# Splitting the last expert's final down-projection and scatter into three column pieces

A Trainium2 kernel in raw Bass, reviewed for correctness before it was run.

## The reference

~~~python
import jax, jax.numpy as jnp
from jax import lax
import numpy as np
D_MODEL = 1024
BATCH = 1
SEQ = 256
DEPTH = 2
CONV_WIDTH = 512
CONV_HEADS = 8
CONV_HEAD_DIM = CONV_WIDTH // CONV_HEADS
CONV_K = 3
GMLP_WIDTH = 512
GMLP_HEADS = 4
GMLP_HEAD_DIM = GMLP_WIDTH // GMLP_HEADS
CHUNK = 128
MIX_WIDTH = CONV_WIDTH + GMLP_WIDTH
IN_PROJ_WIDTH = 3 * CONV_WIDTH + 2 * GMLP_WIDTH
D_FF_DENSE = 2816
N_EXPERTS = 8
TOP_K = 2
D_FF_EXPERT = 3584
N_DENSE = (DEPTH + 1) // 2
N_MOE = DEPTH // 2
ALPHA = (2 * DEPTH) ** 0.25
BETA = (8 * DEPTH) ** -0.25
LN_EPS = 1e-5
RMS_EPS = 1e-6
kernel_name = "hybrid_conv_sgu_moe_deepnorm"
def layer_norm(x, g, b):
    xf = x.astype(jnp.float32)
    mu = jnp.mean(xf, axis=-1, keepdims=True)
    var = jnp.mean(jnp.square(xf - mu), axis=-1, keepdims=True)
    return ((xf - mu) * lax.rsqrt(var + LN_EPS)).astype(x.dtype) * g + b
def head_rms_norm(y, n_heads, head_dim):
    bsz, s, _ = y.shape
    yf = y.astype(jnp.float32).reshape(bsz, s, n_heads, head_dim)
    yf = yf * lax.rsqrt(jnp.mean(jnp.square(yf), axis=-1, keepdims=True) + RMS_EPS)
    return yf.reshape(bsz, s, n_heads * head_dim).astype(y.dtype)
def causal_short_conv(h, w):
    hp = jnp.pad(h, ((0, 0), (CONV_K - 1, 0), (0, 0)))
    return w[0] * hp[:, :-2] + w[1] * hp[:, 1:-1] + w[2] * hp[:, 2:]
def chunked_spatial_gating(u, v, v_g, v_b, w_s, b_s):
    bsz, s, _ = v.shape
    v = layer_norm(v, v_g, v_b)
    v = v.reshape(bsz, s // CHUNK, CHUNK, GMLP_HEADS, GMLP_HEAD_DIM)
    causal = jnp.tril(jnp.ones((CHUNK, CHUNK), dtype=bool))
    w_causal = jnp.where(causal, w_s, jnp.zeros_like(w_s))
    z = jnp.einsum("hts,bnshd->bnthd", w_causal, v) + b_s.T[None, None, :, :, None]
    return u * z.reshape(bsz, s, GMLP_WIDTH)
def hybrid_mixer(x, w_in, conv_w, v_g, v_b, w_s, b_s, out_g, w_out):
    proj = x @ w_in
    b_gate, c_gate, h, u, v = jnp.split(
        proj, [CONV_WIDTH, 2 * CONV_WIDTH, 3 * CONV_WIDTH, 3 * CONV_WIDTH + GMLP_WIDTH], axis=-1)
    y_conv = b_gate * causal_short_conv(c_gate * h, conv_w)
    y_sg = chunked_spatial_gating(jax.nn.gelu(u, approximate=False), jax.nn.gelu(v, approximate=False),
                                  v_g, v_b, w_s, b_s)
    y = jnp.concatenate([head_rms_norm(y_conv, CONV_HEADS, CONV_HEAD_DIM),
                         head_rms_norm(y_sg, GMLP_HEADS, GMLP_HEAD_DIM)], axis=-1) * out_g
    return y @ w_out
def swiglu(x, wg, wu, wd):
    return (jax.nn.silu(x @ wg) * (x @ wu)) @ wd
def moe_swiglu(x, w_router, we_gate, we_up, we_down):
    logits = (x @ w_router).astype(jnp.float32)
    top_vals, top_idx = lax.top_k(logits, TOP_K)
    gates = jax.nn.softmax(top_vals, axis=-1)
    combine = jnp.einsum("bske,bsk->bse", jax.nn.one_hot(top_idx, N_EXPERTS, dtype=jnp.float32), gates)
    combine = combine.astype(x.dtype)
    out = jnp.zeros_like(x)
    for e in range(N_EXPERTS):
        out = out + combine[..., e:e + 1] * swiglu(x, we_gate[e], we_up[e], we_down[e])
    return out
def setup_inputs(seed: int = 0) -> dict:
    key = jax.random.key(seed)
    ks = jax.random.split(key, 24)
    n = jax.random.normal
    f32 = jnp.float32
    return {
        "x": n(ks[0], (BATCH, SEQ, D_MODEL), f32),
        "w_in": n(ks[1], (DEPTH, D_MODEL, IN_PROJ_WIDTH), f32) * D_MODEL ** -0.5,
        "conv_w": n(ks[2], (DEPTH, CONV_K, CONV_WIDTH), f32) * CONV_K ** -0.5,
        "v_g": 1.0 + 0.01 * n(ks[3], (DEPTH, GMLP_WIDTH), f32),
        "v_b": 0.01 * n(ks[4], (DEPTH, GMLP_WIDTH), f32),
        "w_s": n(ks[5], (DEPTH, GMLP_HEADS, CHUNK, CHUNK), f32) * CHUNK ** -0.5,
        "b_s": 1.0 + 0.01 * n(ks[6], (DEPTH, GMLP_HEADS, CHUNK), f32),
        "out_g": 1.0 + 0.01 * n(ks[7], (DEPTH, MIX_WIDTH), f32),
        "w_out": n(ks[8], (DEPTH, MIX_WIDTH, D_MODEL), f32) * (BETA * MIX_WIDTH ** -0.5),
        "ln1_g": 1.0 + 0.01 * n(ks[9], (DEPTH, D_MODEL), f32),
        "ln1_b": 0.01 * n(ks[10], (DEPTH, D_MODEL), f32),
        "ln2_g": 1.0 + 0.01 * n(ks[11], (DEPTH, D_MODEL), f32),
        "ln2_b": 0.01 * n(ks[12], (DEPTH, D_MODEL), f32),
        "w_gate": n(ks[13], (N_DENSE, D_MODEL, D_FF_DENSE), f32) * D_MODEL ** -0.5,
        "w_up": n(ks[14], (N_DENSE, D_MODEL, D_FF_DENSE), f32) * D_MODEL ** -0.5,
        "w_down": n(ks[15], (N_DENSE, D_FF_DENSE, D_MODEL), f32) * (BETA * D_FF_DENSE ** -0.5),
        "w_router": n(ks[16], (N_MOE, D_MODEL, N_EXPERTS), f32) * D_MODEL ** -0.5,
        "we_gate": n(ks[17], (N_MOE, N_EXPERTS, D_MODEL, D_FF_EXPERT), f32) * D_MODEL ** -0.5,
        "we_up": n(ks[18], (N_MOE, N_EXPERTS, D_MODEL, D_FF_EXPERT), f32) * D_MODEL ** -0.5,
        "we_down": n(ks[19], (N_MOE, N_EXPERTS, D_FF_EXPERT, D_MODEL), f32) * (BETA * D_FF_EXPERT ** -0.5),
    }
def reference(x, w_in, conv_w, v_g, v_b, w_s, b_s, out_g, w_out, ln1_g, ln1_b, ln2_g, ln2_b,
              w_gate, w_up, w_down, w_router, we_gate, we_up, we_down):
    for i in range(DEPTH):
        mix = hybrid_mixer(x, w_in[i], conv_w[i], v_g[i], v_b[i], w_s[i], b_s[i], out_g[i], w_out[i])
        x = layer_norm(ALPHA * x + mix, ln1_g[i], ln1_b[i])
        if i % 2 == 0:
            ffn = swiglu(x, w_gate[i // 2], w_up[i // 2], w_down[i // 2])
        else:
            ffn = moe_swiglu(x, w_router[i // 2], we_gate[i // 2], we_up[i // 2], we_down[i // 2])
        x = layer_norm(ALPHA * x + ffn, ln2_g[i], ln2_b[i])
    return x
_drawn_inputs = setup_inputs
def setup_inputs(seed=0):
    import zlib
    import numpy as np
    out = dict(_drawn_inputs(seed))
    spreads = {}
    factors = {'v_g': 8.0,
     'v_b': 8.0,
     'b_s': 8.0,
     'out_g': 8.0,
     'ln1_g': 3.076,
     'ln1_b': 2.963,
     'ln2_g': 3.458,
     'ln2_b': 3.134}
    for name, (base, spread) in spreads.items():
        noise = np.random.default_rng([zlib.crc32(name.encode()), seed]).standard_normal(out[name].shape)
        drawn = base * np.exp(spread * noise) if base else spread * noise
        out[name] = __import__('jax').numpy.asarray(drawn.astype(out[name].dtype))
    for name, factor in factors.items():
        out[name] = (out[name] * factor).astype(out[name].dtype)
    return out
~~~

## The kernel before

This version passed the check below.

Parts that the change does not touch are left out, as marked.

~~~python
import concourse.bass as bass
from concourse import mybir
from contextlib import ExitStack
P = 128
BANK = 512
DEPTH = 2
ALPHA = (2 * DEPTH) ** 0.25
LN_EPS = 1e-5
RMS_EPS = 1e-6
TINY = 2.0 ** -126
TOP_K = 2
def hybrid_trunk_kernel(nc, x_in, w_in, conv_w, v_g, v_b, w_s, b_s, out_g, w_out, ln1_g, ln1_b, ln2_g, ln2_b,
                        w_gate, w_up, w_down, w_router, we_gate, we_up, we_down, out):
    f32 = mybir.dt.float32
    f32r = mybir.dt.float32r
    i32 = mybir.dt.int32
    ALU = mybir.AluOpType
    ACT = mybir.ActivationFunctionType
    X = mybir.AxisListType.X
    ds = bass.ds
    _, TOK, D = x_in.shape
    NT = TOK // P
    KD = D // P
    CW = conv_w.shape[2]
    TAPS = conv_w.shape[1]
    CB = CW // P
    GW = v_g.shape[1]
    HEADS = w_s.shape[1]
    E = we_gate.shape[1]
    FF_D = w_gate.shape[2]
    FF_E = we_gate.shape[3]
    CONV_HD = 64
    PIECE = 2048
    RING = 6
    PARTS = 4
    HALF = 2 * P
    COL = 512
    MIX = 2 * 5 + 4
    GROUPS = FF_D // HALF
    STEPS = FF_E // COL
    N_STEPS = E * STEPS
    E_PIECES = 6 * STEPS
    MOE_PIECES = 6 * N_STEPS
    DENSE_AT = MIX
    MIX1_AT = DENSE_AT + 3 * GROUPS
    MOE_AT = MIX1_AT + MIX
    assert FF_D % HALF == 0 and FF_E % COL == 0 and STEPS > 5
    FIRST = ((0, 0, 2), (0, 2, 4), (0, 4, 6), (0, 6, 8), (1, 0, 4), (1, 4, 8))
# ... lines 49 to 59 left out
    with ctx:
        def sb(name, shape, dt=f32):
            return ctx.enter_context(nc.sbuf_tensor(name, shape, dt))
        def sem(name):
            return ctx.enter_context(nc.semaphore(name))
# ... lines 65 to 79 left out
        N_CHAN = DEPTH * (TAPS * CB + KD) + KD
# ... lines 81 to 91 left out
        with ExitStack() as mixers:
            def early(name, shape):
                return mixers.enter_context(nc.sbuf_tensor(name, shape, f32))
# ... lines 95 to 105 left out
        slot_rows = nc.dram_tensor("slot_rows", [(E - 1) * P, D], f32, kind="Internal").ap()
        token_rows = nc.dram_tensor("token_rows", [TOK, D], f32, kind="Internal").ap()
# ... lines 108 to 139 left out
            a[:, :].rearrange("p (i k t) -> p i k t", i=2, k=KD) for a in (a_hi, a_lo)))
        first_hi_tokens, first_lo_tokens = (
            a[:, :].rearrange("p (i k t) -> p k i t", i=2, k=KD) for a in (a_hi, a_lo))
        h_hi, h_lo = (a[:, 0:4 * TOK].rearrange("p (i b t) -> p i b t", i=2, b=2) for a in (a_hi, a_lo))
        stats = small[:, 0:12]
        mv = [small[:, 12:14], small[:, 14:16]]
        var_eps = small[:, 16:20]
        rstd = small[:, 20:24]
        eps_rms = small[:, 24:25]
        neg_half = small[:, 25:26]
        eps_ln = small[:, 26:27]
        row_sums = small[:, 182:186]
        neg_mean = small[:, 186:188]
        squares = small[:, 188:190]
        router_bias = small[:, 190:198]
        logits = small[:, 32:48].rearrange("p (n e) -> p n e", n=NT)
        first_oh = small[:, 48:64].rearrange("p (n e) -> p n e", n=NT)
        second_oh = small[:, 64:80].rearrange("p (n e) -> p n e", n=NT)
        tmp_e = small[:, 80:96].rearrange("p (n e) -> p n e", n=NT)
        combine = small[:, 112:128].rearrange("p (n e) -> p n e", n=NT)
        place = small[:, 128:144]
        slot_of = small[:, 144:162].rearrange("p (n e) -> p n e", n=NT)
        gap = small[:, 170:172]
        exp_gap = small[:, 172:174]
        g_first = small[:, 174:176]
        g_second = small[:, 176:178]
        den = small[:, 178:180]
        most = small[:, 180:181]
        row_of = small[:, 0:4]
        weight_of = small[:, 4:8]
        usable_rows, usable_gates, usable_tmp = (small[:, a:a + NT * (E - 1)].rearrange("p (n e) -> p n e", n=NT)
                                                 for a in (32, 128, 80))
        O_G = DEPTH * TAPS * CB
        O_B = O_G + DEPTH * KD
# ... lines 174 to 178 left out
        accp = ctx.enter_context(nc.psum_tensor("accp", [P, 4, BANK], f32))
        turn = ctx.enter_context(nc.psum_tensor("turn", [P, 4, BANK], f32))
# ... lines 181 to 243 left out
        def fills(p):
            doubled = p >= DENSE_AT and p % RING in (DENSE_AT % RING, (DENSE_AT + 1) % RING)
            return p // RING + (1 if p % RING > 1 else 0) + (1 if doubled else 0)
        def transposed(build, n, half=1):
            return 2 * (NT * build + n) + half + 1
        def added(j):
            return NT + j
        ROWS = [(n, k) for n in range(NT) for k in range(TOP_K)]
        ALL_ROWS = len(ROWS)
        def over_piece(e, j):
            return e * E_PIECES + (j + 1)
        def half_of(e, b):
            return 2 * (e - 2) + b
        def tokens_at(e, s):
            return (e + 1, s - 3) if s in (3, 4) and 0 < e < E - 1 else None
        SCATTER = [(n, half) for n in range(NT) for half in range(2)]
        block = ctx.enter_context(nc.Block())
        @block.sync
        def _(sp):
            def load(p, src):
                if p >= RING:
                    sp.wait_ge(*split_of(p - RING))
                dst = raw[:, p % RING, :].rearrange("p (k f) -> p k f", k=src.shape[1])
                sp.dma_start(dst, src).then_inc(slot_filled[p % RING], 16)
            def half_rows(w, half, c0, width):
                return w[half * BANK:(half + 1) * BANK, c0:c0 + width].rearrange("(k p) f -> p k f", p=P)
            def columns(w, c0):
                return w[:, c0:c0 + HALF].rearrange("(k p) f -> p k f", p=P)
            def rows(w, r0):
                return w[r0:r0 + HALF, :].rearrange("(j p) d -> p j d", p=P)
            def mixer(at, l, between):
# ... lines 275 to 310 left out
            for half in range(2):
# ... lines 312 to 314 left out
                for i, w in enumerate((w_gate, w_up)):
                    sp.dma_start(dst[:, :, i, :], half_rows(w[0], half, 0, HALF)).then_inc(slot_filled[p % RING], 16)
            for j in range(1, GROUPS):
                load(dense_gate(j), columns(w_gate[0], j * HALF))
# ... lines 319 to 341 left out
        def _(pool):
# ... lines 343 to 409 left out
            for j, (n, k) in enumerate(ROWS):
                if n:
                    pool.wait_ge(acc_added, added(j - TOP_K + 1))
                nc.gpsimd.indirect_dma_start((ys_rows, more_rows)[k][:], None, slot_rows, bass.IndirectOffsetOnAxis(
                    ap=rows_of[:, j:j + 1], axis=0)).then_inc(rows_loaded[k], 16)
# ... lines 415 to 417 left out
        def _(act):
# ... lines 419 to 452 left out
            for l in range(DEPTH):
# ... lines 454 to 476 left out
                nc.scalar.preload_act_table(ACT.Ln)
                def roots(group, mean_sem, means, buf):
                    for i in range(2):
                        act.wait_ge(mean_sem, 2 * l + i + 1)
# ... lines 481 to 486 left out
                def round_y(group, i):
                    act.wait_ge(y_normed, 4 * l + 2 * group + i + 1)
                    c = CB * group + 2 * i
                    nc.scalar.copy(y_hi[:, c:c + 2, :], y[:, c:c + 2, :]).then_inc(y_hi_ready, 1)
                if l == 0:
                    act.wait_ge(consts_ready, 1)
# ... lines 493 to 512 left out
                if l == 0:
# ... lines 514 to 517 left out
                    for j in range(GROUPS):
                        p = DENSE_AT + 3 * j + 3
                        if j == 0:
                            used(dense_up(0))
                            nc.scalar.activation(silu_buf[:, 0], accp[:, 0:2, 0:HALF], ACT.Silu).then_inc(silu_ready, 1)
                            split_hi(p + 1)
                            act.wait_ge(h_turned, 1)
                            nc.scalar.copy(h_hi[:, 0], accp[:, 2, :].rearrange("p (b t) -> p b t", b=2)).then_inc(
                                h_hi_ready, 1)
                            split_hi(p + 2)
                            continue
                        used(dense_gate(j))
                        nc.scalar.copy(gate_rest, turn[:, 0:2, HALF:BANK]).then_inc(gate_copied, 1)
                        split_hi(p)
                        act.wait_ge(gate_summed, j)
                        nc.scalar.activation(silu_buf[:, j % 2], silu_buf[:, j % 2], ACT.Silu).then_inc(silu_ready, 1)
                        if j < GROUPS - 1:
                            used(dense_up(j))
                            nc.scalar.copy(up_rest, turn[:, 2:4, HALF:BANK]).then_inc(up_copied, 1)
                            split_hi(p + 1)
                        act.wait_ge(h_whole, j + 1)
                        nc.scalar.copy(h_hi[:, j % 2], h_buf[:, j % 2]).then_inc(h_hi_ready, 1)
                        split_hi(p + 2 if j < GROUPS - 1 else p + 1)
                    round_tile(2, 0)
# ... lines 542 to 544 left out
            def row_variance(number, n, to):
                i = NT * (number - 2) + n + 1
                act.wait_ge(row_mean, i)
                nc.scalar.activation(to, x[:, n, :], ACT.Square, bias=neg_mean[:, n:n + 1],
                                     accum_out=squares[:, n:n + 1]).then_inc(row_squares, 1)
                act.wait_ge(row_squares, i)
                nc.scalar.activation(var_eps[:, 2 + n:3 + n], squares[:, n:n + 1], ACT.Identity, bias=eps_ln,
                                     scale=1.0 / D).then_inc(ln_var, 1)
            for n in range(NT):
# ... lines 554 to 560 left out
                act.wait_ge(ln_norm, transposed(2, n, 1))
                nc.scalar.copy(x_hi[:, n, :], x[:, n, :]).then_inc(x_hi_ready, 1)
            split_hi(MOE_AT + 3)
            nc.scalar.preload_act_table(ACT.Exp)
            for b in range(4):
                act.wait_ge(gathered, b + 1)
                nc.scalar.copy(first_hi_tokens[:, 2 * b:2 * b + 2], pairs_hi[:, 2 * b:2 * b + 2]).then_inc(xg_hi_ready, 1)
            act.wait_ge(gap_ready, 1)
            nc.scalar.activation(exp_gap, gap, ACT.Exp).then_inc(gap_exp, 1)
# ... lines 570 to 573 left out
            def round_h(i):
                act.wait_ge(e_hT, i + 1)
                nc.scalar.copy(hT_hi[:], accp[:, 2, :]).then_inc(e_hT_hi, 1)
            def round_last_h():
                act.wait_ge(e_hT, N_STEPS)
                for half in range(2):
# ... lines 580 to 582 left out
                    cols = slice(half * HALF, (half + 1) * HALF)
                    nc.scalar.copy(hT_hi[:, cols], accp[:, 2, cols]).then_inc(e_hT_hi, 1)
            def keep_ys(e):
                used(step_down(STEPS * (e + 1) - 1) + 1)
                if e:
                    act.wait_ge(ys_written, 16 * e)
                nc.scalar.copy(ys_rows[:], y_sum).then_inc(ys_kept, 1)
            def copy_pick():
                act.wait_ge(slots_written, 1)
                nc.scalar.copy(pickT[:, 1, :], accp[:, 3, TOK:2 * TOK]).then_inc(slots_read, 1)
            def round_tokens(e, half):
                act.wait_ge(xg_turned, half_of(e, half) + 1)
                nc.scalar.copy(xg_hi[e % 2][:, 4 * half:4 * half + 4, :], misc_tokens).then_inc(xg_rounded, 1)
            def after_up(i):
                e, s = divmod(i, STEPS)
# ... lines 598 to 606 left out
            for i in range(N_STEPS):
# ... lines 608 to 611 left out
                    splits(b + 3, b + 4)
                silu_step(i)
                if i:
                    round_h(i - 1)
                    splits(b + 5, b + 6)
                else:
                    split_hi(b + 4)
                    for n in range(NT):
                        act.wait_ge(x_lo_ready, NT + 1)
                        act.wait_ge(tokens_written, 16 * NT)
                        nc.scalar.activation(x[:, n, :], x[:, n, :], ACT.Copy, scale=ALPHA).then_inc(acc_added, 1)
                after_up(i)
            split_hi(MOE_AT + MOE_PIECES - 1)
            round_last_h()
            def finish_rounding():
                for c in range(2):
                    cols = slice(c * BANK, (c + 1) * BANK)
                    act.wait_ge(half_summed, c + 1)
                    nc.scalar.copy(ys_hi[:, cols], accp[:, c, :]).then_inc(last_ys_hi, 1)
            def finish_variances():
                act.wait_ge(*split_of(MOE_AT + MOE_PIECES - 1))
                for n in range(NT):
                    row_variance(3, n, raw[:, 0, 0:D])
            def overflow(e):
                def load(j, src):
                    if j >= 2:
                        act.wait_ge(over_split, over_piece(e, j - 2))
                    act.dma_start(raw[:, j % 2, :].rearrange("p (k f) -> p k f", k=src.shape[1]),
                                  src).then_inc(over_loaded, 16)
                def round_piece(j):
                    act.wait_ge(over_loaded, e * (16 * E_PIECES) + 16 * (j + 1))
                    if j >= PARTS:
                        act.wait_ge(over_used, over_piece(e, j - PARTS))
                    nc.scalar.copy(w_hi[:, j % PARTS, :], raw[:, j % 2, :]).then_inc(over_hi, 1)
                wg, wu, wd = (w[0, ds(e, 1)].rearrange("o (k p) f -> p (o k) f", p=P) for w in (we_gate, we_up, we_down))
                act.wait_ge(over_gathered, e + 1)
                nc.scalar.copy(xg_hi[0], slots_hi).then_inc(over_xg, 1)
                nc.scalar.copy(xg_lo[0], slots_lo).then_inc(over_xg, 1)
                nc.scalar.copy(pickT[:, 0, :], accp[:, 3, 0:TOK]).then_inc(over_xg, 1)
                for s in range(STEPS):
                    for i, w in enumerate((wg, wu)):
# ... lines 653 to 657 left out
                    nc.scalar.activation(silu_e[:, 0, :], turn[:, 0, :], ACT.Silu).then_inc(over_silu, 1)
                    act.wait_ge(over_hT, e * STEPS + (s + 1))
                    nc.scalar.copy(hT_hi[:], accp[:, 2, :]).then_inc(over_hT_hi, 1)
                    for half in range(2):
                        load(6 * s + 4 + half, wd[:, 4 * s + 2 * half:4 * s + 2 * half + 2, :])
                        round_piece(6 * s + 4 + half)
                act.wait_ge(over_used, over_piece(e, E_PIECES - 1))
                nc.scalar.copy(ys_hi[:], y_sum).then_inc(over_ys_hi, 1)
            fullest = act.value_load(most_i, min_val=0, max_val=TOK)
            with act.If(fullest <= P):
                finish_rounding()
                finish_variances()
            with act.Else():
                finish_rounding()
                act.wait_ge(*split_of(MOE_AT + MOE_PIECES - 1))
                act.wait_ge(acc_added, added(ALL_ROWS + 4))
                with act.Fori(0, E) as e:
                    overflow(e)
                finish_variances()
        @block.vector
        def _(dve):
            steps = [0]
            def step(ins):
                steps[0] += 1
                ins.then_inc(dve_step, 1)
                dve.wait_ge(dve_step, steps[0])
            def rest_of(out, whole, hi):
                return nc.vector.tensor_tensor(out, whole, hi.bitcast(f32), ALU.subtract)
            def split_lo(p):
                dve.wait_ge(hi_done, p - 1)
                rest_of(w_lo[:, p % PARTS, :], raw[:, p % RING, :], w_hi[:, p % PARTS, :]).then_inc(split_done, 1)
            def splits(first, last):
                for p in range(first, last + 1):
# ... lines 691 to 709 left out
            def layer_norm(number, last_piece):
                def sums(n, half):
                    if n and half:
                        used(last_piece)
# ... lines 714 to 721 left out
                def normalise(n):
# ... lines 723 to 729 left out
                    for half in range(2):
                        cols = slice(half * BANK, (half + 1) * BANK)
                        nc.vector.scalar_tensor_tensor(out=x[:, n, cols], in0=x[:, n, cols],
                                                       scalar=rstd[:, 2 + n:3 + n], in1=ln_rows[:, 1, cols],
                                                       op0=ALU.mult, op1=ALU.add).then_inc(ln_norm, 1)
                def rest_of_half(half):
                    rest_of_xT(number + 1, 0, half, turn[:, half, :].rearrange("p (k t) -> p k t", t=P))
# ... lines 737 to 748 left out
                rest_of_tile(number + 1, 1)
            def negative_mean(n):
                nc.vector.tensor_scalar(neg_mean[:, n:n + 1], row_sums[:, 2 * n:2 * n + 1],
                                        row_sums[:, 2 * n + 1:2 * n + 2], -1.0 / D, ALU.add, ALU.mult).then_inc(row_mean, 1)
            def router_sum(n, half):
                if n and half:
# ... lines 755 to 762 left out
            def centre(n):
                negative_mean(n)
                dve.wait_ge(row_mean, n + 1)
                for half in range(2):
                    cols = slice(half * BANK, (half + 1) * BANK)
                    nc.vector.scalar_tensor_tensor(out=centred[:, n, cols], in0=x[:, n, cols],
                                                   scalar=neg_mean[:, n:n + 1], in1=ln_rows[:, 0, cols],
                                                   op0=ALU.add, op1=ALU.mult).then_inc(centred_ready, 1)
            def finish_tile(n):
                dve.wait_ge(centred_ready, 2 * n + 2)
                dve.wait_ge(ln_rstd, NT * 2 + n + 1)
                nc.vector.scalar_tensor_tensor(out=x[:, n, :], in0=centred[:, n, :], scalar=rstd[:, 2 + n:3 + n],
                                               in1=ln_rows[:, 1, :], op0=ALU.mult, op1=ALU.add).then_inc(ln_norm, 2)
            def choose(e):
                for n in range(NT):
# ... lines 778 to 785 left out
            def first_part(c):
                p, k0, k1 = FIRST[c]
                dve.wait_ge(first_hi, c + 1)
                part = slice(k0 * HALF, k1 * HALF)
                rest_of(w_lo[:, p, part], raw[:, p, part], w_hi[:, p, part]).then_inc(first_split, 1)
            for half in range(2):
                rest_of_xT(0, 0, half, turn[:, half, :].rearrange("p (k t) -> p k t", t=P))
# ... lines 793 to 799 left out
            for l in range(DEPTH):
# ... lines 801 to 803 left out
                for n in range(NT):
# ... lines 805 to 810 left out
                    step(nc.vector.tensor_tensor(v[:, n, :], v[:, n, :], v_rows[:, 0, :], ALU.mult))
                    nc.vector.tensor_tensor(v[:, n, :], v[:, n, :], v_rows[:, 1, :], ALU.add).then_inc(v_ready, 1)
                if l == 0:
                    dve.wait_ge(chan_transposed, 1)
# ... lines 815 to 886 left out
                else:
# ... lines 888 to 899 left out
                    for j in range(GROUPS):
# ... lines 901 to 930 left out
                        whole = accp[:, 2, :].rearrange("p (b t) -> p b t", b=2) if j == 0 else h_buf[:, j % 2]
                        rest_of(h_lo[:, j % 2], whole, h_hi[:, j % 2]).then_inc(h_ready, 1)
                        if j < GROUPS - 1:
                            split_lo(p + 2)
# ... lines 935 to 948 left out
            def low_rows(n, cols):
                dve.wait_ge(x_hi_ready, n + 1)
                rest_of(x_lo[:, n, cols], x[:, n, cols], x_hi[:, n, cols]).then_inc(x_lo_ready, 1)
            def bcast(a):
                return a.unsqueeze(2).to_broadcast([P, NT, E])
# ... lines 954 to 992 left out
            step(nc.vector.tensor_tensor(tmp_e, tmp_e, logits, ALU.mult))
            nc.vector.tensor_reduce(gap, tmp_e, X, ALU.add).then_inc(gap_ready, 1)
            splits(MOE_AT + 2, MOE_AT + 3)
            dve.wait_ge(gap_exp, 1)
# ... lines 997 to 1007 left out
            def rest_of_h(i):
                dve.wait_ge(e_hT_hi, i + 1)
                rest_of(hT_lo[:], accp[:, 2, :], hT_hi[:]).then_inc(e_hT_lo, 1)
            def rest_of_last_h():
                for half in range(2):
                    dve.wait_ge(e_hT_hi, N_STEPS + half)
                    cols = slice(half * HALF, (half + 1) * HALF)
                    rest_of(hT_lo[:, cols], accp[:, 2, cols], hT_hi[:, cols]).then_inc(e_hT_lo, 1)
            def usable_choices():
                step(nc.vector.scalar_tensor_tensor(
# ... lines 1018 to 1028 left out
            def rest_of_tokens(e, half):
                dve.wait_ge(xg_rounded, half_of(e, half) + 1)
                ks = slice(4 * half, 4 * half + 4)
                rest_of(xg_lo[e % 2][:, ks, :], misc_tokens, xg_hi[e % 2][:, ks, :]).then_inc(xg_done, 1)
            def add_rows(j):
                n, k = ROWS[j]
                dve.wait_ge(acc_added, added(j))
                dve.wait_ge(rows_loaded[k], 16 * (n + 1))
                nc.vector.scalar_tensor_tensor(out=x[:, n, :], in0=(ys_rows, more_rows)[k][:],
                                               scalar=weight_of[:, j:j + 1], in1=x[:, n, :], op0=ALU.mult,
                                               op1=ALU.add).then_inc(acc_added, 1)
            def after_up(i):
                e, s = divmod(i, STEPS)
# ... lines 1042 to 1057 left out
                    rest_of_tokens(*at)
            for i in range(N_STEPS):
                b = step_at(i)
                if i:
                    splits(b + 1, b + 4)
                    rest_of_h(i - 1)
                    splits(b + 5, b + 6)
                else:
                    split_lo(b + 4)
                times_up(i)
                after_up(i)
            split_lo(MOE_AT + MOE_PIECES - 1)
            rest_of_last_h()
            def finish_experts(means):
                dve.wait_ge(acc_added, added(ALL_ROWS))
                for c in range(2):
                    cols = slice(c * BANK, (c + 1) * BANK)
                    dve.wait_ge(last_ys_hi, c + 1)
                    rest_of(ys_lo[:, cols], accp[:, c, :], ys_hi[:, cols]).then_inc(last_ys, 1)
                    for n in range(NT):
                        dve.wait_ge(scattered, 2 * c + n + 1)
                        nc.vector.scalar_tensor_tensor(out=x[:, n, cols], in0=turn[:, 2 * n + c, :],
                                                       scalar=combine[:, n, E - 1:E], in1=x[:, n, cols],
                                                       op0=ALU.mult, op1=ALU.add,
                                                       accum_out=row_sums[:, 2 * n + c:2 * n + c + 1]).then_inc(
                                                           acc_added, 1)
                        if c and means:
                            dve.wait_ge(acc_added, added(ALL_ROWS + 3 + n))
                            negative_mean(n)
            def finish_rows():
                dve.wait_ge(ln_reloaded, 32 * 3)
                dve.wait_ge(e_hT, N_STEPS)
                for n in range(NT):
                    dve.wait_ge(row_mean, NT + n + 1)
                    nc.vector.scalar_tensor_tensor(out=centred[:, n, :], in0=x[:, n, :], scalar=neg_mean[:, n:n + 1],
                                                   in1=ln_rows[:, 0, :], op0=ALU.add, op1=ALU.mult).then_inc(out_scaled, 1)
                for n, cols in ((0, slice(0, D)), (1, slice(0, BANK)), (1, slice(BANK, D))):
                    dve.wait_ge(out_scaled, n + 1)
                    dve.wait_ge(ln_rstd, NT * 3 + n + 1)
                    nc.vector.scalar_tensor_tensor(out=x[:, n, cols], in0=centred[:, n, cols],
                                                   scalar=rstd[:, 2 + n:3 + n], in1=ln_rows[:, 1, cols],
                                                   op0=ALU.mult, op1=ALU.add).then_inc(out_ready, 1)
            def overflow(e):
                for n in range(NT):
# ... lines 1102 to 1104 left out
                def rest_of_piece(j):
                    dve.wait_ge(over_hi, over_piece(e, j))
                    rest_of(w_lo[:, j % PARTS, :], raw[:, j % 2, :], w_hi[:, j % PARTS, :]).then_inc(over_split, 1)
                for s in range(STEPS):
                    for j in range(4):
# ... lines 1110 to 1113 left out
                    dve.wait_ge(over_hT_hi, e * STEPS + (s + 1))
                    rest_of(hT_lo[:], accp[:, 2, :], hT_hi[:]).then_inc(over_hT_lo, 1)
                    for j in range(4, 6):
                        rest_of_piece(6 * s + j)
                dve.wait_ge(over_ys_hi, e + 1)
                rest_of(ys_lo[:], y_sum, ys_hi[:]).then_inc(over_ys, 1)
                for j, (n, half) in enumerate(SCATTER):
                    cols = slice(half * BANK, (half + 1) * BANK)
                    dve.wait_ge(over_scattered, e * 4 + (j + 1))
                    nc.vector.scalar_tensor_tensor(out=x[:, n, cols], in0=turn[:, j, :],
                                                   scalar=combine[:, n, ds(e, 1)], in1=x[:, n, cols], op0=ALU.mult,
                                                   op1=ALU.add).then_inc(over_added, 1)
                dve.wait_ge(over_added, e * 4 + 4)
            dve.wait_ge(counts_ready, 1)
            fullest = dve.value_load(most_i, min_val=0, max_val=TOK)
            with dve.If(fullest <= P):
                finish_experts(True)
                finish_rows()
            with dve.Else():
                finish_experts(False)
                dve.wait_ge(acc_added, added(ALL_ROWS + 4))
                with dve.Fori(0, E) as e:
                    overflow(e)
                for n in range(NT):
                    for c in range(2):
                        nc.vector.tensor_reduce(row_sums[:, 2 * n + c:2 * n + c + 1],
                                                x[:, n, c * BANK:(c + 1) * BANK], X, ALU.add).then_inc(over_sums, 1)
                    dve.wait_ge(over_sums, 2 * n + 2)
                    negative_mean(n)
                finish_rows()
        @block.tensor
        def _(pe):
            def split(p):
                pe.wait_ge(*split_of(p))
                return w_hi[:, p % PARTS, :], w_lo[:, p % PARTS, :]
            def split_columns(p):
                return [a.rearrange("p (k f) -> p k f", k=KD) for a in split(p)]
            def split_rows(p):
                return [a.rearrange("p (j d) -> p j d", j=2) for a in split(p)]
            def product(to, left, right, start, stop, **group):
                (lh, ll), (rh, rl) = left, right
                nc.tensor.matmul(to, lh, rh, start=start, stop=False, **group)
# ... lines 1156 to 1400 left out
            keep_clock(2, 0)
            def gather(part, to, k0, k1, which):
                for k in range(k0, k1):
                    for n in range(NT):
# ... lines 1405 to 1422 left out
            def half_down(half, w, first, last_one):
# ... lines 1424 to 1430 left out
                return last
            def scatter(e, j, to):
                n, half = SCATTER[j]
                cols = slice(half * BANK, (half + 1) * BANK)
# ... lines 1435 to 1440 left out
                    half_step(turn[:, 2 * (i % 2) + which, :], half, (xg_hi[e % 2], xg_lo[e % 2]),
                              split(step_at(i) + 2 * which + half)).then_inc(piece_used, 1)
            def down(i):
                s = i % STEPS
                pe.wait_ge(e_hT_lo, i + 1)
                if i == 0:
                    pe.wait_ge(counts_ready, 1)
                for half in range(2):
                    if half and i == N_STEPS - 2:
                        pe.wait_ge(e_h, N_STEPS)
                        transpose_h(h_e[:, (N_STEPS - 1) % 2, :]).then_inc(e_hT, 1)
                    half_down(half, split(step_down(i) + half), s == 0 and half == 0,
                              s == STEPS - 1 and half == 1).then_inc(piece_used, 1)
            def last_down():
                first = step_down(N_STEPS - 1)
                for c in range(2):
                    cols = slice(c * BANK, (c + 1) * BANK)
                    for j in range(4):
                        if j % 2 == 0:
                            pe.wait_ge(e_hT_lo, N_STEPS + j // 2)
                            wh, wl = split_rows(first + j // 2)
                        if c and j == 3:
                            last_scatter(0)
                        at = slice(j * P, (j + 1) * P)
                        last = product(accp[:, c, :], (hT_hi[:, at], hT_lo[:, at]),
                                       (wh[:, j % 2, cols], wl[:, j % 2, cols]), False, j == 3)
                    last.then_inc(half_summed, 1)
            def last_scatter(c):
                pe.wait_ge(slots_read, 1)
                pe.wait_ge(last_ys, c + 1)
                for n in range(NT):
                    j = SCATTER.index((n, c))
                    scatter(E - 1, j, turn[:, j, :]).then_inc(scattered, 1)
            def sum_tokens(e):
                pe.wait_ge(pick_ready, e + 2)
                if e > 2:
                    pe.wait_ge(xg_done, half_of(e, 0))
                for i in range(2):
                    for n in range(NT):
                        last = nc.tensor.matmul(accp[:, 3, 2 * i:2 * i + 2], pick[:, n, i, :], token_ids[:, n, :],
                                                start=(n == 0), stop=(n == NT - 1))
                last.then_inc(tokens_summed, 1)
            def turn_tokens(e, half):
                pe.wait_ge(tokens_loaded, 16 * (e - 1))
                pe.wait_ge(tokens_known, e // 2)
                if half_of(e, half):
                    pe.wait_ge(xg_done, half_of(e, half))
                for k in range(4):
# ... lines 1489 to 1502 left out
            def first_gate():
# ... lines 1504 to 1510 left out
                for k in range(KD):
# ... lines 1512 to 1515 left out
                    if k % 4 == 3:
                        last.then_inc(piece_used, 1)
            def gather_first(part, to, ready):
                for n in range(NT):
                    for k in range(KD):
# ... lines 1521 to 1541 left out
                elif i < N_STEPS:
                    if i % STEPS == 0 and i > STEPS:
                        pe.wait_ge(xg_done, half_of(i // STEPS, 0) + 2)
                    rows_step(i, 0)
                if 0 < i < N_STEPS:
                    pe.wait_ge(e_h, i)
                    transpose_h(h_e[:, (i - 1) % 2, :]).then_inc(e_hT, 1)
                if i < N_STEPS:
                    rows_step(i, 1)
                    after_up(i)
                if i:
                    if i < N_STEPS:
                        down(i - 1)
                    else:
                        last_down()
            last_scatter(1)
            def overflow(e):
                pe.wait_ge(over_pick, e + 1)
                gather(x_hi, slots_hi, 0, KD, 0)
                gather(x_lo, slots_lo, 0, KD, 0)
                transpose_pick(0).then_inc(over_gathered, 1)
                pe.wait_ge(over_xg, e * 3 + 3)
                for s in range(STEPS):
                    for j in range(4):
                        pe.wait_ge(over_split, over_piece(e, 6 * s + j))
                        half_step(turn[:, j // 2, :], j % 2, (xg_hi[0], xg_lo[0]),
                                  [a[:, (6 * s + j) % PARTS, :] for a in (w_hi, w_lo)]).then_inc(over_used, 1)
                    pe.wait_ge(over_h, e * STEPS + (s + 1))
                    transpose_h(h_e[:, 0, :]).then_inc(over_hT, 1)
                    pe.wait_ge(over_hT_lo, e * STEPS + (s + 1))
                    for half in range(2):
                        pe.wait_ge(over_split, over_piece(e, 6 * s + 4 + half))
                        part = (6 * s + 4 + half) % PARTS
                        half_down(half, (w_hi[:, part, :], w_lo[:, part, :]), s == 0 and half == 0,
                                  s == STEPS - 1 and half == 1).then_inc(over_used, 1)
                pe.wait_ge(over_ys, e + 1)
                for j in range(4):
                    scatter(0, j, turn[:, j, :]).then_inc(over_scattered, 1)
            fullest = pe.value_load(most_i, min_val=0, max_val=TOK)
            with pe.If(fullest > P):
                pe.wait_ge(acc_added, added(ALL_ROWS + 4))
                with pe.Fori(0, E) as e:
                    overflow(e)
_INS = ["x", "w_in", "conv_w", "v_g", "v_b", "w_s", "b_s", "out_g", "w_out", "ln1_g", "ln1_b", "ln2_g", "ln2_b",
        "w_gate", "w_up", "w_down", "w_router", "we_gate", "we_up", "we_down"]
def kernel(**inputs):
    import numpy as np
    import concourse.bacc as bacc
    from concourse.bass_utils import run_bass_kernel_spmd
    nc = bacc.Bacc("TRN2", target_bir_lowering=False, num_devices=1)
    arrays, args = {}, []
    for name in _INS:
        a = np.ascontiguousarray(inputs[name])
        arrays[f"in_{name}"] = a
        args.append(nc.dram_tensor(f"in_{name}", a.shape, mybir.dt.from_np(a.dtype), kind="ExternalInput").ap())
    shape = arrays["in_x"].shape
    out = nc.dram_tensor("out_x", shape, mybir.dt.float32, kind="ExternalOutput").ap()
# ... lines 1599 to 1602 left out
~~~

## The change

The tail of the last expert is a serial chain: sum a half, round it, take its rest, scatter it, add it to x. The change cuts the 1024 output columns into pieces of 512, 256 and 256, so that the final piece, whose chain nothing hides, is only half as long. The scatters of the first two pieces are slipped between the last piece's products. The row sums for the final layer norm gain a third partial, `more_sums`, which is folded in before the means are taken.

~~~diff
--- before.py
+++ after.py
@@ -151,8 +151,9 @@
         row_sums = small[:, 182:186]
         neg_mean = small[:, 186:188]
         squares = small[:, 188:190]
         router_bias = small[:, 190:198]
+        more_sums = small[:, 198:200]
         logits = small[:, 32:48].rearrange("p (n e) -> p n e", n=NT)
         first_oh = small[:, 48:64].rearrange("p (n e) -> p n e", n=NT)
         second_oh = small[:, 64:80].rearrange("p (n e) -> p n e", n=NT)
         tmp_e = small[:, 80:96].rearrange("p (n e) -> p n e", n=NT)
@@ -255,8 +256,15 @@
         def half_of(e, b):
             return 2 * (e - 2) + b
         def tokens_at(e, s):
             return (e + 1, s - 3) if s in (3, 4) and 0 < e < E - 1 else None
+        LAST = [slice(0, BANK), slice(BANK, BANK + HALF), slice(BANK + HALF, D)]
+        def last_bank(n, cols):
+            half, at = divmod(cols.start, BANK)
+            return turn[:, 2 * n + half, at:at + cols.stop - cols.start]
+        def last_sum(cols):
+            half, at = divmod(cols.start, BANK)
+            return accp[:, half, at:at + cols.stop - cols.start]
         SCATTER = [(n, half) for n in range(NT) for half in range(2)]
         block = ctx.enter_context(nc.Block())
         @block.sync
         def _(sp):
@@ -623,12 +631,11 @@
                 after_up(i)
             split_hi(MOE_AT + MOE_PIECES - 1)
             round_last_h()
             def finish_rounding():
-                for c in range(2):
-                    cols = slice(c * BANK, (c + 1) * BANK)
+                for c, cols in enumerate(LAST):
                     act.wait_ge(half_summed, c + 1)
-                    nc.scalar.copy(ys_hi[:, cols], accp[:, c, :]).then_inc(last_ys_hi, 1)
+                    nc.scalar.copy(ys_hi[:, cols], last_sum(cols)).then_inc(last_ys_hi, 1)
             def finish_variances():
                 act.wait_ge(*split_of(MOE_AT + MOE_PIECES - 1))
                 for n in range(NT):
                     row_variance(3, n, raw[:, 0, 0:D])
@@ -669,9 +676,9 @@
                 finish_variances()
             with act.Else():
                 finish_rounding()
                 act.wait_ge(*split_of(MOE_AT + MOE_PIECES - 1))
-                act.wait_ge(acc_added, added(ALL_ROWS + 4))
+                act.wait_ge(acc_added, added(ALL_ROWS + NT * len(LAST)))
                 with act.Fori(0, E) as e:
                     overflow(e)
                 finish_variances()
         @block.vector
@@ -1069,22 +1076,36 @@
             split_lo(MOE_AT + MOE_PIECES - 1)
             rest_of_last_h()
             def finish_experts(means):
                 dve.wait_ge(acc_added, added(ALL_ROWS))
-                for c in range(2):
-                    cols = slice(c * BANK, (c + 1) * BANK)
+                def rest_of_sums(c):
+                    cols = LAST[c]
                     dve.wait_ge(last_ys_hi, c + 1)
-                    rest_of(ys_lo[:, cols], accp[:, c, :], ys_hi[:, cols]).then_inc(last_ys, 1)
+                    rest_of(ys_lo[:, cols], last_sum(cols), ys_hi[:, cols]).then_inc(last_ys, 1)
+                def add_last(c, n, sums):
+                    cols = LAST[c]
+                    dve.wait_ge(scattered, NT * c + n + 1)
+                    nc.vector.scalar_tensor_tensor(out=x[:, n, cols], in0=last_bank(n, cols),
+                                                   scalar=combine[:, n, E - 1:E], in1=x[:, n, cols], op0=ALU.mult,
+                                                   op1=ALU.add, accum_out=sums).then_inc(acc_added, 1)
+                rest_of_sums(0)
+                rest_of_sums(1)
+                for n in range(NT):
+                    add_last(0, n, row_sums[:, 2 * n:2 * n + 1])
+                for n in range(NT):
+                    add_last(1, n, more_sums[:, n:n + 1])
+                rest_of_sums(2)
+                if means:
+                    dve.wait_ge(acc_added, added(ALL_ROWS + 2 * NT))
                     for n in range(NT):
-                        dve.wait_ge(scattered, 2 * c + n + 1)
-                        nc.vector.scalar_tensor_tensor(out=x[:, n, cols], in0=turn[:, 2 * n + c, :],
-                                                       scalar=combine[:, n, E - 1:E], in1=x[:, n, cols],
-                                                       op0=ALU.mult, op1=ALU.add,
-                                                       accum_out=row_sums[:, 2 * n + c:2 * n + c + 1]).then_inc(
-                                                           acc_added, 1)
-                        if c and means:
-                            dve.wait_ge(acc_added, added(ALL_ROWS + 3 + n))
-                            negative_mean(n)
+                        last = nc.vector.tensor_tensor(row_sums[:, 2 * n:2 * n + 1], row_sums[:, 2 * n:2 * n + 1],
+                                                       more_sums[:, n:n + 1], ALU.add)
+                    step(last)
+                for n in range(NT):
+                    add_last(2, n, row_sums[:, 2 * n + 1:2 * n + 2])
+                    if means:
+                        dve.wait_ge(acc_added, added(ALL_ROWS + 2 * NT + n + 1))
+                        negative_mean(n)
             def finish_rows():
                 dve.wait_ge(ln_reloaded, 32 * 3)
                 dve.wait_ge(e_hT, N_STEPS)
                 for n in range(NT):
@@ -1130,9 +1151,9 @@
                 finish_experts(True)
                 finish_rows()
             with dve.Else():
                 finish_experts(False)
-                dve.wait_ge(acc_added, added(ALL_ROWS + 4))
+                dve.wait_ge(acc_added, added(ALL_ROWS + NT * len(LAST)))
                 with dve.Fori(0, E) as e:
                     overflow(e)
                 for n in range(NT):
                     for c in range(2):
@@ -1452,26 +1473,28 @@
                     half_down(half, split(step_down(i) + half), s == 0 and half == 0,
                               s == STEPS - 1 and half == 1).then_inc(piece_used, 1)
             def last_down():
                 first = step_down(N_STEPS - 1)
-                for c in range(2):
-                    cols = slice(c * BANK, (c + 1) * BANK)
+                for c, cols in enumerate(LAST):
                     for j in range(4):
                         if j % 2 == 0:
                             pe.wait_ge(e_hT_lo, N_STEPS + j // 2)
                             wh, wl = split_rows(first + j // 2)
-                        if c and j == 3:
-                            last_scatter(0)
+                        if c == 2 and j in (0, 3):
+                            last_scatter(j // 3)
                         at = slice(j * P, (j + 1) * P)
-                        last = product(accp[:, c, :], (hT_hi[:, at], hT_lo[:, at]),
+                        last = product(last_sum(cols), (hT_hi[:, at], hT_lo[:, at]),
                                        (wh[:, j % 2, cols], wl[:, j % 2, cols]), False, j == 3)
                     last.then_inc(half_summed, 1)
             def last_scatter(c):
+                cols = LAST[c]
                 pe.wait_ge(slots_read, 1)
                 pe.wait_ge(last_ys, c + 1)
                 for n in range(NT):
-                    j = SCATTER.index((n, c))
-                    scatter(E - 1, j, turn[:, j, :]).then_inc(scattered, 1)
+                    for part in (ys_hi, ys_lo):
+                        last = nc.tensor.matmul(last_bank(n, cols), pickT[:, 1, n * P:(n + 1) * P], part[:, cols],
+                                                start=(part is ys_hi), stop=(part is ys_lo))
+                    last.then_inc(scattered, 1)
             def sum_tokens(e):
                 pe.wait_ge(pick_ready, e + 2)
                 if e > 2:
                     pe.wait_ge(xg_done, half_of(e, 0))
@@ -1553,9 +1576,9 @@
                     if i < N_STEPS:
                         down(i - 1)
                     else:
                         last_down()
-            last_scatter(1)
+            last_scatter(2)
             def overflow(e):
                 pe.wait_ge(over_pick, e + 1)
                 gather(x_hi, slots_hi, 0, KD, 0)
                 gather(x_lo, slots_lo, 0, KD, 0)
@@ -1578,9 +1601,9 @@
                 for j in range(4):
                     scatter(0, j, turn[:, j, :]).then_inc(over_scattered, 1)
             fullest = pe.value_load(most_i, min_val=0, max_val=TOK)
             with pe.If(fullest > P):
-                pe.wait_ge(acc_added, added(ALL_ROWS + 4))
+                pe.wait_ge(acc_added, added(ALL_ROWS + NT * len(LAST)))
                 with pe.Fori(0, E) as e:
                     overflow(e)
 _INS = ["x", "w_in", "conv_w", "v_g", "v_b", "w_s", "b_s", "out_g", "w_out", "ln1_g", "ln1_b", "ln2_g", "ln2_b",
         "w_gate", "w_up", "w_down", "w_router", "we_gate", "we_up", "we_down"]
~~~

## The check

The check is the build for the chip, then a run in the instruction-level simulator with its race detector on. The run must end, and the outputs must be finite and agree with the reference within bounds. The ways it can end:

A. it passes
B. a data race: two accesses to the same memory (SBUF, PSUM or DRAM) that nothing orders, a PSUM bank conflict among them
C. a semaphore race: a wait that different increments can meet, or an increment or clear that is not ordered with a wait and can change what the wait sees
D. deadlock or hang: instructions wait on each other for ever, whether the build finds the cycle, the simulator stops, or the run times out
E. NaN or inf turns up in an output or on the way
F. wrong values: finite, but they differ from the reference by more than the check allows
G. a read of memory that was never written or still holds another tile's data, or an access out of bounds
H. the build refuses the kernel: no space, an operand or instruction that the hardware rules do not allow, or a check of the builder such as low-precision accumulation
I. the chip stops the program with an error

## The review, before the run

**accp bank 1: the main risk.** `last_sum` puts piece 1 in `accp[:, 1, 0:256]` and piece 2 in `accp[:, 1, 256:512]`. Before the change, each piece of `last_down` owned a whole bank. The tensor engine filled bank 1 while the scalar and vector engines read bank 0.

The accesses to bank 1 now run as follows:
- PE ends c=1 and raises `half_summed` to 2.
- ACT then reads columns 0:256 in `finish_rounding` (`nc.scalar.copy(ys_hi[:, cols], last_sum(cols))`) and raises `last_ys_hi` to 2.
- DVE reads the same columns in `rest_of_sums(1)` and raises `last_ys` to 2.
- At c=2, j=0, PE calls `last_scatter(0)`, which waits only for `slots_read` and `last_ys >= 1`. It then writes columns 256:512 for j=0, 1 and 2, nine matmuls if `product` issues three.
- PE waits for `last_ys >= 2` only in `last_scatter(1)`, before j=3.

So the j=0..2 writes are unordered with ACT's and DVE's reads of piece 1. `last_ys >= 1` covers piece 0 only. The bytes are disjoint, but bank and partitions are the same. The Trainium skill's page "PSUM — Partial Sum Buffer" says that a TensorE write and another engine's read of one bank and quadrant collide even at disjoint columns, and that the guard must be per bank.

`last_scatter(0)` may delay PE by about as long as the two short reads take. That is timing, not a semaphore. Waiting for `last_ys >= 2` before c=2's first product would close the gap.

**The other side of that bank.** ACT reads piece 2 after `half_summed` 3. PE reaches that only after waiting for `last_ys` 2, so DVE's piece 1 read is finished. This is safe.

**turn banks.** Piece 0 uses banks 0 and 2; pieces 1 and 2 use halves of 1 and 3. Scatter 2 waits for `last_ys >= 3`. `rest_of_sums(2)` raises that after both `add_last(1, n)` in DVE order, so the old readers have left. Within one scatter, n=0 and n=1 use different banks. `start` clears written bits, not piece 1's data.

**Accumulation.** `last_down` keeps `start=False`. Earlier down steps set the bits of all 512 columns, so both quarter pieces add correctly. Piece 1 passes `stop` before piece 2 continues in the same bank. The chip ignores that flag, but a group check could object.

**Deadlock.** DVE runs rest 0, rest 1, adds 0, adds 1, rest 2, adds 2. Rest 1 needs only `half_summed` 2. Scatter 1 needs rest 1. Piece 2's end needs scatter 1. Rest 2 needs piece 2, and scatter 2 needs rest 2. There is no cycle.

**Counts.**
- `half_summed`, `last_ys_hi` and `last_ys` each reach 3.
- `scattered` reaches 6, and the waits `NT * c + n + 1` run 1 to 6.
- `acc_added` ends at 2 + 4 + 6 = 12, and all three shown overflow waits use `ALL_ROWS + NT * len(LAST)`.
- `step(last)` runs only in the `means=True` branch. No shown step follows on the other path, so `steps` stays consistent.

**Row sums.** The wait for `ALL_ROWS + 2 * NT` covers all four earlier accumulator outputs before the fold. `step(last)` covers both folds by in-order completion. Each `negative_mean(n)` waits for its own piece 2 add. The overflow path recomputes the sums.

**Shapes.** `LAST` covers 0:512, 512:768 and 768:1024, and no output crosses a bank. `pickT[:, 1, ...]` is where `copy_pick` puts the last expert's matrix. `more_sums` takes columns 198:200 of `small`, whose width is not shown; a width of 198 would break the build.

**Numerics.** Only the grouping of the row-sum partials changes, which is harmless.

**Least trust:** the c=2 products into `accp[:, 1, 256:512]`, issued while piece 1 of that bank is still being read.

Chances: A 29%, B 55%, C 2%, D 2%, E 1%, F 3%, G 3%, H 4%, I 1%.
Forecast: B.

## The result

The version failed with a data race.

~~~text
PsumBankConflict: PSUM bank conflict (core 0): PE WRITE(accp) and the earlier Activation READ(accp) both use PSUM bank 1, partitions 0-31, and nothing orders them: the earlier instruction is Activation instruction #656 and engine PE is only synchronized with Activation instructions through #655. Two engines may not access one 2048-byte PSUM bank within the same 32-partition quadrant at the same time, reads included and whether or not their bytes overlap (here partitions 0-127 on Activation and 0-127 on PE): the bank is one single-ported RAM per partition and the hardware does not arbitrate. On trn2 the NEFF runs to completion and NRT reports TRAINIUM_NC_ERROR_TYPE_PSUM_COLLISION (NRT_EXEC_COMPLETED_WITH_ERR, code 1004), a colliding read can return corrupted data and a colliding Activation or DVE write is mostly dropped; measured for every pairing of a PE write, an Activation read or write and a DVE read or write in one block, clean across quadrants and across banks. Order the two with a semaphore wait, or put them on different banks. (neuron-cc's scheduler fences such pairs, in a pass concourse does not run; Tile serializes the accesses to each PSUM bank.)
Prior Instruction I-2719 : ACT TensorCopy wait:S[half_summed]>=2 out=[dt.float32r@ys_hi_set+512:[[1024, 128], [1, 256]]] in=[dt.float32@accp_set+512:[[2048, 128], [1, 256]]]  update:S[last_ys_hi]++1
Current Instruction I-12629 :  PE Matmult out=[dt.float32@accp_set+768:[[2048, 128], [1, 256]]] in=[dt.float32r@w_hi_set+6912:[[8192, 128], [1, 256]], dt.float32r@hT_hi_set:[[512, 128], [1, 128]]] start_tensor_calc=False stop_tensor_calc=False tile_size=(128, 128) tile_position=(0, 0) 
~~~

## The repair

A later version passed the same check. Against the failing version:

~~~diff
--- before.py
+++ after.py
@@ -253,20 +253,19 @@
         ALL_ROWS = len(ROWS)
         def over_piece(e, j):
             return e * E_PIECES + (j + 1)
         def half_of(e, b):
             return 2 * (e - 2) + b
         def tokens_at(e, s):
             return (e + 1, s - 3) if s in (3, 4) and 0 < e < E - 1 else None
         LAST = [slice(0, BANK), slice(BANK, BANK + HALF), slice(BANK + HALF, D)]
         def last_bank(n, cols):
-            half, at = divmod(cols.start, BANK)
-            return turn[:, 2 * n + half, at:at + cols.stop - cols.start]
+            return turn[:, 2 * n + (cols.start == BANK), :cols.stop - cols.start]
         def last_sum(cols):
             half, at = divmod(cols.start, BANK)
             return accp[:, half, at:at + cols.stop - cols.start]
         SCATTER = [(n, half) for n in range(NT) for half in range(2)]
         block = ctx.enter_context(nc.Block())
         @block.sync
         def _(sp):
             def load(p, src):
                 if p >= RING:
@@ -1087,25 +1086,22 @@
                     nc.vector.scalar_tensor_tensor(out=x[:, n, cols], in0=last_bank(n, cols),
                                                    scalar=combine[:, n, E - 1:E], in1=x[:, n, cols], op0=ALU.mult,
                                                    op1=ALU.add, accum_out=sums).then_inc(acc_added, 1)
                 rest_of_sums(0)
                 rest_of_sums(1)
                 for n in range(NT):
                     add_last(0, n, row_sums[:, 2 * n:2 * n + 1])
                 for n in range(NT):
                     add_last(1, n, more_sums[:, n:n + 1])
-                rest_of_sums(2)
                 if means:
                     dve.wait_ge(acc_added, added(ALL_ROWS + 2 * NT))
-                    for n in range(NT):
-                        last = nc.vector.tensor_tensor(row_sums[:, 2 * n:2 * n + 1], row_sums[:, 2 * n:2 * n + 1],
-                                                       more_sums[:, n:n + 1], ALU.add)
-                    step(last)
+                    step(nc.vector.tensor_tensor(row_sums[:, 0:4:2], row_sums[:, 0:4:2], more_sums, ALU.add))
+                rest_of_sums(2)
                 for n in range(NT):
                     add_last(2, n, row_sums[:, 2 * n + 1:2 * n + 2])
                     if means:
                         dve.wait_ge(acc_added, added(ALL_ROWS + 2 * NT + n + 1))
                         negative_mean(n)
             def finish_rows():
                 dve.wait_ge(ln_reloaded, 32 * 3)
                 dve.wait_ge(e_hT, N_STEPS)
                 for n in range(NT):
@@ -1473,28 +1469,33 @@
                     half_down(half, split(step_down(i) + half), s == 0 and half == 0,
                               s == STEPS - 1 and half == 1).then_inc(piece_used, 1)
             def last_down():
                 first = step_down(N_STEPS - 1)
                 for c, cols in enumerate(LAST):
                     for j in range(4):
                         if j % 2 == 0:
                             pe.wait_ge(e_hT_lo, N_STEPS + j // 2)
                             wh, wl = split_rows(first + j // 2)
-                        if c == 2 and j in (0, 3):
-                            last_scatter(j // 3)
+                        if c == 2 and j == 0:
+                            last_scatter(0)
+                            pe.wait_ge(last_ys, 2)
+                        if c == 2 and j == 2:
+                            last_scatter(1)
                         at = slice(j * P, (j + 1) * P)
                         last = product(last_sum(cols), (hT_hi[:, at], hT_lo[:, at]),
-                                       (wh[:, j % 2, cols], wl[:, j % 2, cols]), False, j == 3)
+                                       (wh[:, j % 2, cols], wl[:, j % 2, cols]), False, j == 3, skip_group_check=c == 2)
                     last.then_inc(half_summed, 1)
             def last_scatter(c):
                 cols = LAST[c]
                 pe.wait_ge(slots_read, 1)
                 pe.wait_ge(last_ys, c + 1)
+                if c == 2:
+                    pe.wait_ge(acc_added, added(ALL_ROWS + NT))
                 for n in range(NT):
                     for part in (ys_hi, ys_lo):
                         last = nc.tensor.matmul(last_bank(n, cols), pickT[:, 1, n * P:(n + 1) * P], part[:, cols],
                                                 start=(part is ys_hi), stop=(part is ys_lo))
                     last.then_inc(scattered, 1)
             def sum_tokens(e):
                 pe.wait_ge(pick_ready, e + 2)
                 if e > 2:
                     pe.wait_ge(xg_done, half_of(e, 0))
~~~

## Which parts matter

Each of these was run through the same check:

- only the part of the repair at lines 262 to 263 (from `half, at = divmod(cols.start, BANK)`) of the failing version: failed with a data race, as before
- only the part of the repair at lines 1096 to 1102 (from `rest_of_sums(2)`) of the failing version: failed with a data race, as before
- only the part of the repair at lines 1482 to 1486 (from `if c == 2 and j in (0, 3):`) of the failing version: passed the check
- only the part of the repair at lines 1492 to 1492 (from `for n in range(NT):`) of the failing version: failed with a data race, as before

## Why

**The fault.** `LAST` cuts the output columns into 0:512, 512:768 and 768:1024. Through `last_sum`, pieces 1 and 2 become `accp[:, 1, 0:256]` and `accp[:, 1, 256:512]`, the two halves of PSUM bank 1. Before the change, each piece of `last_down` had a bank to itself.

The order of events is this:
- PE ends c=1 and raises `half_summed` to 2.
- ACT may then run `nc.scalar.copy(ys_hi[:, cols], last_sum(cols))` for piece 1, reading bank 1. DVE reads the same columns in `rest_of_sums(1)` and raises `last_ys` to 2.
- PE goes on to c=2, j=0 and calls `last_scatter(0)`. That waits for `pe.wait_ge(last_ys, c + 1)` with c=0, so for 1. It covers ACT's and DVE's reads of piece 0 only.
- PE then issues the products into `accp[:, 1, 256:512]`. The wait for `last_ys` 2 comes only in `last_scatter(1)`, before j=3.

The message matches this. One partition of `accp` holds 2048 elements, and a bank holds 512. ACT's input at `accp_set+512` is bank 1, column 0, and its `wait:S[half_summed]>=2` marks trip c=1. PE's output at `accp_set+768` is bank 1, column 256, so c=2. Its `hT_hi_set` operand has offset 0, which is j=0.

PE is synchronised with ACT through #655. That fits the piece 0 copy, which PE learns of through `last_ys` 1. The piece 1 copy is #656. DVE's read of piece 1 lies in the same gap, but the tool reports one pair only.

**What removes it.** The group at lines 1482 to 1486, run alone, passed. Within it the explaining line is the new `pe.wait_ge(last_ys, 2)` before c=2's first product. `last_ys` reaches 2 when DVE's `rest_of_sums(1)` completes. That instruction had waited for `last_ys_hi` 2, so ACT's copy was complete as well. One wait therefore orders both readers before PE's write. This is a real cure, since the accesses can no longer overlap.

The same group also moves `last_scatter(1)` from j=3 to j=2 and passes `skip_group_check=c == 2`. Neither orders the c=2, j=0 write. The wait alone is not run, and neither is the wait without the `skip_group_check`. Piece 1 ends with `stop` true and piece 2 goes on in the same bank with `start` False. Whether a group check would have refused that after the race was closed is not settled.

**What has nothing to do with it.** Each of these, run alone, failed with a data race as before:
- The new `last_bank` changes `turn`, not `accp`. It puts piece 2's scatter into piece 0's banks.
- The wait `pe.wait_ge(acc_added, added(ALL_ROWS + NT))` in `last_scatter(2)` belongs with that move. It holds piece 2's scatter until both `add_last(0, n)` have read those banks.
- The DVE lines fold both `more_sums` in one instruction and move `rest_of_sums(2)` after it.

Because the passing run kept the old `last_bank` and the old DVE order, those were acceptable to the check as they stood.

## On a chip

Yes, whenever the accesses coincide: the Trainium skill's page "PSUM — Partial Sum Buffer" reports that a TensorE write and a ScalarE or VectorE read in one bank and quadrant raise `PSUM_COLLISION` (status 1004) even at disjoint columns, and that the reader mostly gets wrong data. Here that would corrupt piece 1 of `ys_hi` or `ys_lo`. Whether the short reads would still be running when PE's write begins on a chip is not run.

## The review in hindsight

The review named the pair of accesses that the tool reported, and chose the right letter. The deciding step was to ask which reads the semaphore in force at c=2, j=0 actually covers: "`last_ys >= 1` covers piece 0 only." It then refused to count the disjoint columns as safety and compared banks instead.

It also set aside the argument that `last_scatter(0)` delays PE long enough: "That is timing, not a semaphore." The wait it proposed, `last_ys >= 2` before c=2's first product, is the one the repair inserts.

Its judgement that the `turn` banks and the DVE order were safe is borne out, since the run that kept both passed. Its remark that a group check could object to piece 1's `stop` remains open, because the passing group of lines also sets `skip_group_check`.

## What to carry to other kernels

When a change cuts a PSUM result into pieces smaller than a bank, list for each bank which engine still reads one piece while TensorE starts the next. Disjoint columns do not help, because the hazard is per bank and quadrant. Check that the wait in force before the first write of the new piece counts the readers of the neighbouring piece in that bank, and not only those of an older piece. Other work issued in between, such as a scatter, may delay the write, but the delay does not order it.
